# A change to a kernel

A Trainium2 kernel in Tile. Each change is traced through the code before it is run; then its result is given, and at the end why.

## The reference

~~~python
import math
import jax, jax.numpy as jnp
from jax import lax
import numpy as np
D_MODEL = 2048
BATCH = 1
SEQ = 256
DEPTH = 2
N_MIXERS = 2
CONV_WIDTH = 31
SSM_GROUP = 16
SSM_GROUPS = D_MODEL // SSM_GROUP
SSM_STATE = 64
D_FF = 4 * D_MODEL
N_CONV_LAYERS = (DEPTH + 1) // 2
N_SSM_LAYERS = DEPTH // 2
EPS = 1e-6
DT_MIN = 1e-3
DT_MAX = 1e-1
kernel_name = "interleaved_conformer_conv_s5_hybrid"
def rms_norm(x, g):
    xf = x.astype(jnp.float32)
    y = xf * lax.rsqrt(jnp.mean(xf * xf, axis=-1, keepdims=True) + EPS)
    return (y * g.astype(jnp.float32)).astype(x.dtype)
def layer_norm(x, g, b):
    xf = x.astype(jnp.float32)
    mu = jnp.mean(xf, axis=-1, keepdims=True)
    xc = xf - mu
    var = jnp.mean(xc * xc, axis=-1, keepdims=True)
    y = xc * lax.rsqrt(var + EPS) * g.astype(jnp.float32) + b.astype(jnp.float32)
    return y.astype(x.dtype)
def conv_module(h, w_in, b_in, dw, dw_b, ln_g, ln_b, w_out, b_out):
    u = h @ w_in + b_in
    a, gate = jnp.split(u, 2, axis=-1)
    v = a * jax.nn.sigmoid(gate)
    v = lax.conv_general_dilated(
        v, dw[:, None, :], window_strides=(1,),
        padding=[(CONV_WIDTH - 1, 0)],
        dimension_numbers=("NWC", "WIO", "NWC"),
        feature_group_count=D_MODEL) + dw_b
    v = layer_norm(v, ln_g, ln_b)
    v = jax.nn.silu(v)
    return v @ w_out + b_out
def ssm_module(h, lam_re, lam_im, log_dt, b_re, b_im, c_re, c_im, d_skip, w_glu):
    f32 = jnp.float32
    bsz, L, _ = h.shape
    u = h.astype(f32).reshape(bsz, L, SSM_GROUPS, SSM_GROUP)
    dt = jnp.exp(log_dt.astype(f32))[:, None]
    lr = lam_re.astype(f32)
    li = lam_im.astype(f32)
    mag = jnp.exp(lr * dt)
    ab_re = mag * jnp.cos(li * dt)
    ab_im = mag * jnp.sin(li * dt)
    nr = ab_re - 1.0
    ni = ab_im
    den = lr * lr + li * li
    k_re = ((nr * lr + ni * li) / den)[..., None]
    k_im = ((ni * lr - nr * li) / den)[..., None]
    br = b_re.astype(f32)
    bi = b_im.astype(f32)
    bb_re = k_re * br - k_im * bi
    bb_im = k_re * bi + k_im * br
    bu_re = jnp.einsum("blgc,gpc->blgp", u, bb_re)
    bu_im = jnp.einsum("blgc,gpc->blgp", u, bb_im)
    a_re = jnp.broadcast_to(ab_re, bu_re.shape)
    a_im = jnp.broadcast_to(ab_im, bu_im.shape)
    def combine(e1, e2):
        a1r, a1i, b1r, b1i = e1
        a2r, a2i, b2r, b2i = e2
        return (a2r * a1r - a2i * a1i,
                a2r * a1i + a2i * a1r,
                a2r * b1r - a2i * b1i + b2r,
                a2r * b1i + a2i * b1r + b2i)
    _, _, s_re, s_im = lax.associative_scan(combine, (a_re, a_im, bu_re, bu_im), axis=1)
    y = (jnp.einsum("blgp,gcp->blgc", s_re, c_re.astype(f32))
         - jnp.einsum("blgp,gcp->blgc", s_im, c_im.astype(f32)))
    y = y.reshape(bsz, L, D_MODEL) + d_skip.astype(f32) * h.astype(f32)
    y = jax.nn.gelu(y).astype(h.dtype)
    z = y @ w_glu
    val, gate = jnp.split(z, 2, axis=-1)
    return val * jax.nn.sigmoid(gate)
def mlp(h, w_up, w_down):
    a = jax.nn.relu(h @ w_up)
    return (a * a) @ w_down
def setup_inputs(seed: int = 0) -> dict:
    key = jax.random.key(seed)
    ks = jax.random.split(key, 24)
    f32 = jnp.float32
    D, NC, NS, G, P, C = D_MODEL, N_CONV_LAYERS, N_SSM_LAYERS, SSM_GROUPS, SSM_STATE, SSM_GROUP
    def nrm(k, shape, scale):
        return jax.random.normal(k, shape, f32) * scale
    x = jax.random.normal(ks[0], (BATCH, SEQ, D), f32)
    mix_norm = 1.0 + nrm(ks[1], (DEPTH, D), 0.02)
    conv_w_in = nrm(ks[2], (NC, D, 2 * D), D ** -0.5)
    conv_b_in = nrm(ks[3], (NC, 2 * D), 0.02)
    conv_dw = nrm(ks[4], (NC, CONV_WIDTH, D), CONV_WIDTH ** -0.5)
    conv_dw_b = nrm(ks[5], (NC, D), 0.02)
    conv_ln_g = 1.0 + nrm(ks[6], (NC, D), 0.02)
    conv_ln_b = nrm(ks[7], (NC, D), 0.02)
    conv_w_out = nrm(ks[8], (NC, D, D), D ** -0.5)
    conv_b_out = nrm(ks[9], (NC, D), 0.02)
    ssm_lambda_re = -0.5 + nrm(ks[10], (NS, G, P), 0.01)
    ssm_lambda_im = (math.pi * jnp.arange(P, dtype=f32))[None, None, :] + nrm(ks[11], (NS, G, P), 0.01)
    ssm_log_dt = jax.random.uniform(ks[12], (NS, G), f32, math.log(DT_MIN), math.log(DT_MAX))
    ssm_b_re = nrm(ks[13], (NS, G, P, C), (2 * C) ** -0.5)
    ssm_b_im = nrm(ks[14], (NS, G, P, C), (2 * C) ** -0.5)
    ssm_c_re = nrm(ks[15], (NS, G, C, P), P ** -0.5)
    ssm_c_im = nrm(ks[16], (NS, G, C, P), P ** -0.5)
    ssm_d = 1.0 + nrm(ks[17], (NS, D), 0.1)
    ssm_w_glu = nrm(ks[18], (NS, D, 2 * D), D ** -0.5)
    mlp_norm = 1.0 + nrm(ks[19], (DEPTH, D), 0.02)
    mlp_w_up = nrm(ks[20], (DEPTH, D, D_FF), D ** -0.5)
    mlp_w_down = nrm(ks[21], (DEPTH, D_FF, D), D_FF ** -0.5)
    final_norm = 1.0 + nrm(ks[22], (D,), 0.02)
    return {"x": x, "mix_norm": mix_norm,
            "conv_w_in": conv_w_in, "conv_b_in": conv_b_in, "conv_dw": conv_dw,
            "conv_dw_b": conv_dw_b, "conv_ln_g": conv_ln_g, "conv_ln_b": conv_ln_b,
            "conv_w_out": conv_w_out, "conv_b_out": conv_b_out,
            "ssm_lambda_re": ssm_lambda_re, "ssm_lambda_im": ssm_lambda_im,
            "ssm_log_dt": ssm_log_dt, "ssm_b_re": ssm_b_re, "ssm_b_im": ssm_b_im,
            "ssm_c_re": ssm_c_re, "ssm_c_im": ssm_c_im, "ssm_d": ssm_d,
            "ssm_w_glu": ssm_w_glu, "mlp_norm": mlp_norm, "mlp_w_up": mlp_w_up,
            "mlp_w_down": mlp_w_down, "final_norm": final_norm}
def reference(x, mix_norm, conv_w_in, conv_b_in, conv_dw, conv_dw_b, conv_ln_g, conv_ln_b,
              conv_w_out, conv_b_out, ssm_lambda_re, ssm_lambda_im, ssm_log_dt, ssm_b_re,
              ssm_b_im, ssm_c_re, ssm_c_im, ssm_d, ssm_w_glu, mlp_norm, mlp_w_up,
              mlp_w_down, final_norm):
    for i in range(DEPTH):
        h = rms_norm(x, mix_norm[i])
        j = i // N_MIXERS
        if i % N_MIXERS == 0:
            x = x + conv_module(h, conv_w_in[j], conv_b_in[j], conv_dw[j], conv_dw_b[j],
                                conv_ln_g[j], conv_ln_b[j], conv_w_out[j], conv_b_out[j])
        else:
            x = x + ssm_module(h, ssm_lambda_re[j], ssm_lambda_im[j], ssm_log_dt[j],
                               ssm_b_re[j], ssm_b_im[j], ssm_c_re[j], ssm_c_im[j],
                               ssm_d[j], ssm_w_glu[j])
        h = rms_norm(x, mlp_norm[i])
        x = x + mlp(h, mlp_w_up[i], mlp_w_down[i])
    return rms_norm(x, final_norm)
_drawn_inputs = setup_inputs
def setup_inputs(seed=0):
    import zlib
    import numpy as np
    out = dict(_drawn_inputs(seed))
    spreads = {}
    factors = {'mix_norm': 3.939,
     'conv_b_in': 4.318,
     'conv_ln_g': 3.927,
     'conv_ln_b': 4.791,
     'conv_b_out': 2.819,
     'ssm_lambda_re': 200.0,
     'ssm_log_dt': 24.584,
     'ssm_b_re': 28.112,
     'ssm_b_im': 29.056,
     'ssm_c_re': 27.32,
     'ssm_c_im': 28.224,
     'final_norm': 22.314,
     'conv_dw_b': 5.63,
     'mlp_norm': 4.579,
     'ssm_lambda_im': 8.0,
     'ssm_d': 6.454}
    for name, (base, spread) in spreads.items():
        noise = np.random.default_rng([zlib.crc32(name.encode()), seed]).standard_normal(out[name].shape)
        drawn = base * np.exp(spread * noise) if base else spread * noise
        out[name] = __import__('jax').numpy.asarray(drawn.astype(out[name].dtype))
    for name, factor in factors.items():
        out[name] = (out[name] * factor).astype(out[name].dtype)
    return out
~~~

## The kernel

This version passes the check below. Parts that the changes do not touch are left out, as marked.

~~~python
from contextlib import ExitStack, nullcontext
from functools import partial
import math
import concourse.bass as bass
import concourse.tile as tile
from concourse import mybir
from concourse.masks import make_identity
from concourse._compat import with_exitstack
F32 = mybir.dt.float32
F32R = mybir.dt.float32r
I32 = mybir.dt.int32
AF = mybir.ActivationFunctionType
ALU = mybir.AluOpType
AX = mybir.AxisListType.X
PSUM = bass.MemoryType.PSUM
DRAM = bass.MemoryType.DRAM
P = 128
EPS = 1e-6
D = 2048
T = 256
KB = D // P
NB = T // P
NS = D // 512
TAPS = 31
PAD = TAPS - 1
G, ST, GC = 128, 64, 16
CH = 8
# ... lines 28 to 34 stand in the diff
        self.tc, self.nc, self.a = tc, tc.nc, a
        self.out = out[0].rearrange("(b p) c -> p b c", p=P)
        self.DF = a["mlp_w_up"].shape[2]
        pool = lambda name, bufs, **k: ctx.enter_context(tc.tile_pool(name=name, bufs=bufs, **k))
        self.const = pool("const", 1)
        self.w = pool("w", 3)
        self.blk = pool("blk", 6)
        self.tmp = pool("tmp", 4)
        self.small = pool("small", 2)
        self.acc = pool("acc", 2, space=PSUM)
        self.ms = pool("ms", 4, space=PSUM)
        self.dram = pool("dram", 1, space=DRAM)
        self.ctx = ctx
        self.t4_guard = tc.tile_pool(name="quad", bufs=6)
        self.quad = self.t4_guard.__enter__()
        self.wide = self.gF = None
        self.steps = []
        self.pending = []
        self.bg = []
        self.rate = self.credit = 0
        self.raws, self.parts, self.also = {}, {}, {}
        self.loaded = 0
        self.fetched = None
        self.barrier = self.lo_gate = None
        self.paced = False
        self.before_load = {}
        self.widen_from = 0
    def blk_tile(self, shape, dt=F32, name="blk"):
        return self.blk.tile(shape, dt, tag="blk", name=name)
    def t4(self, shape, name="t4"):
        return self.quad.tile(shape, F32, tag="t4", name=name)
    def t2(self, shape, name="t2"):
        return self.tmp.tile(shape, F32, tag="t2", name=name, bufs=3)
    def bank(self, shape, name="bank"):
        return self.ms.tile(shape, F32, tag="ms", name=name)
    def acc2(self, name="acc"):
        return self.acc.tile([P, 2, 512], F32, tag="acc", name=name)
    def add(self, view, shape, consume, pre=None):
        self.steps.append((view, shape, consume, pre))
    def add_chain(self, view, chain, consume=None):
        self.steps.append((view, chain, consume, "x"))
    def add_f(self, w2d, k0, c0, consume, pre=None):
        self.add(w2d[k0 * P:(k0 + 8) * P, c0:c0 + 256].rearrange("(k p) n -> p k n", p=P), [P, 8, 256], consume, pre)
    def add_t(self, w2d, k0, c0, consume, pre=None):
        self.add(w2d[k0 * P:(k0 + 4) * P, c0:c0 + 512].rearrange("(k p) n -> p k n", p=P), [P, 4, 512], consume, pre)
    def fetch(self, out, in_):
        with self.behind(self.fetched) if self.fetched is not None else nullcontext():
            self.fetched = self.nc.sync.dma_start(out=out, in_=in_)
    def load(self, i, half=None):
        view, shape, _, pre = self.steps[i]
        for kind in self.before_load.pop(i, ()):
            self.table(*kind)
        self.loaded = i + 1
        chain = None
        if view is None:
            return
        if pre == "x":
            chain, shape = shape, [P, 4, 512]
            if i >= self.widen_from and self.wide is None:
                self.widen()
        nk = shape[1] // 2
        for hf in (0, 1) if half is None else (half,):
            k = slice(hf * nk, hf * nk + nk)
            size = [P, nk] + list(shape[2:])
            if chain is not None:
                if hf in chain:
                    self.nc.gpsimd.dma_start(out=chain[hf], in_=view[:, k], accum_op=ALU.add)
                    continue
                raw = chain[hf] = self.sum_tile(size)
            else:
                raw = self.raws[2 * i + hf] = self.w.tile(size, F32, tag="raw", name="raw", bufs=6)
            if chain is not None:
                self.nc.gpsimd.dma_start(out=raw, in_=view[:, k])
            elif len(shape) == 4:
                for j in range(shape[2]):
                    self.fetch(raw[:, :, j, :], view[:, k, j, :])
            else:
                self.fetch(raw, view[:, k])
    def sum_tile(self, size):
        return self.t4(size, name="sum") if self.wide is None else self.wide.tile(size, F32, tag="wd", name="sum")
# ... lines 115 to 126 left out
        hi = self.w.tile(list(sl.shape), F32R, tag="hi", name="hi", bufs=4)
        lo = self.w.tile(list(sl.shape), F32R, tag="lo", name="lo", bufs=4)
        with self.tc.high_priority(offset=URGENT if urgent else 0):
            self.nc.scalar.activation(hi, sl, AF.Copy)
            eng = self.nc.gpsimd if i in self.pool_lo else self.nc.vector
            if self.barrier is not None and h == 2 * self.barrier + 2:
                self.low_late = lambda: eng.tensor_tensor(out=lo, in0=sl, in1=hi.bitcast(F32), op=ALU.subtract)
                self.parts[h] = (hi, lo)
                return None
            with self.behind(self.lo_gate) if self.lo_gate is not None else nullcontext():
                ins = eng.tensor_tensor(out=lo, in0=sl, in1=hi.bitcast(F32), op=ALU.subtract)
            self.lo_gate = None
            add = ins
            for to, first in self.also.get(i, ()):
                if first is not None:
                    to[half] = self.sum_tile(list(sl.shape))
                with self.behind(add):
                    add = self.tt(to[half], sl, (to if first is None else first)[half], ALU.add)
            if i in self.pool_lo:
                self.pool_ins = ins
            else:
                self.lo_ins = ins
        self.parts[h] = (hi, lo)
        return ins
    def after(self, n, fn):
        self.pending.append([n, fn])
    def tick(self):
        for e in self.pending:
            e[0] -= 1
        due = [e for e in self.pending if e[0] <= 0]
        self.pending = [e for e in self.pending if e[0] > 0]
        for e in due:
            e[1]()
    def pop_bg(self, budget):
        self.credit += budget
        while self.credit > 0 and self.bg:
            c, fn = self.bg.pop(0)
            with self.behind(self.lo_ins) if self.paced else nullcontext():
                fn()
            self.credit -= c
        if not self.bg:
            self.credit = 0
    def flush(self):
        self.pop_bg(1e9)
        self.credit = 0
    def run_steps(self):
        n = 2 * len(self.steps)
        ns = 0
        for h in range(n):
            i, half = divmod(h, 2)
            _, _, consume, pre = self.steps[i]
            if i == self.barrier and half == 0:
                self.barrier = None
                self.presplit = ns
                pre()
                pre, ns = None, self.presplit
            while self.loaded < min(len(self.steps), i + 4):
                self.load(self.loaded)
            while ns < min(n, h + 4, n if self.barrier is None else 2 * self.barrier + 3):
                self.split(ns)
                ns += 1
            if half == 0 and callable(pre):
                pre()
            if consume is None:
                continue
            hi, lo = self.parts.pop(h)
            consume(hi, lo, half)
            self.tick()
            self.pop_bg(self.rate)
        while self.pending:
            self.tick()
    def keep_warm(self, n, after, ps=None):
        ps = self.bank([P, P], name="warm") if ps is None else ps
        with self.behind(after):
            for _ in range(n):
                ins = self.nc.tensor.matmul(ps, lhsT=self.ident, rhs=self.ident, start=True, stop=True)
        return ins
    def mm_f(self, accs, xT, hi, lo, k0, first, last):
        mm = self.nc.tensor.matmul
        cs = [slice(m * P, (m + 1) * P) for m in range(2)]
# ... lines 207 to 212 stand in the diff
        for kk in range(4):
            x = xT(k0 + kk)
            for m in range(2):
                c = slice(m * P, (m + 1) * P)
                mm(accs[m], lhsT=hi[:, kk, c], rhs=x[:, 0, :], start=first and kk == 0, stop=False)
                mm(accs[m], lhsT=hi[:, kk, c], rhs=x[:, 1, :], start=False, stop=False)
                mm(accs[m], lhsT=lo[:, kk, c], rhs=x[:, 0, :], start=False, stop=last and kk == 3)
    def mm_t(self, acc, act, hi, lo, first, last):
        mm = self.nc.tensor.matmul
        for kk in range(2):
            ak = act(kk)
            for b in range(NB):
                t = slice(b * P, (b + 1) * P)
                mm(acc[:, b, :], lhsT=ak[:, 0, t], rhs=hi[:, kk, :], start=first and kk == 0, stop=False)
                mm(acc[:, b, :], lhsT=ak[:, 0, t], rhs=lo[:, kk, :], start=False, stop=False)
                self.mm_last = mm(acc[:, b, :], lhsT=ak[:, 1, t], rhs=hi[:, kk, :], start=False, stop=last and kk == 1)
    def mm_b(self, acc, act, hi, lo, b, c, first, last):
        mm = self.nc.tensor.matmul
        for kk in range(2):
            ak = act(kk, b)
            mm(acc, lhsT=ak[:, 0, :], rhs=hi[:, kk, c], start=first and kk == 0, stop=False)
            mm(acc, lhsT=ak[:, 0, :], rhs=lo[:, kk, c], start=False, stop=False)
            self.mm_last = mm(acc, lhsT=ak[:, 1, :], rhs=hi[:, kk, c], start=False, stop=last and kk == 1)
    def hsplit(self, raw, hi, lo):
        ins = self.nc.scalar.activation(hi, raw, AF.Copy)
        self.low = self.nc.vector.tensor_tensor(out=lo, in0=raw, in1=hi.bitcast(F32), op=ALU.subtract)
        return ins
    def new_hT(self):
        self.hT2 = [self.blk_tile([P, 8, 2, T], F32R, name="hT") for _ in range(2)]
    def hT(self, k):
        return self.hT2[k // 8][:, k % 8]
    def to_features(self, src, g, k0, n):
        nc = self.nc
        for k in range(k0, k0 + n, 2):
            ps = self.bank([P, 2, T], name="xt")
            for kk in range(2):
                for b in range(NB):
                    nc.tensor.transpose(ps[:, kk, b * P:(b + 1) * P], src[:, b, (k + kk) * P:(k + kk + 1) * P], self.ident)
            for kk in range(2):
                gk = g[:, k + kk:k + kk + 1]
                h = self.hT(k + kk)
                nc.scalar.activation(h[:, 0, :], ps[:, kk, :], AF.Copy, scale=gk)
                nc.vector.scalar_tensor_tensor(out=h[:, 1, :], in0=ps[:, kk, :], scalar=gk,
                                               in1=h[:, 0, :].bitcast(F32), op0=ALU.mult, op1=ALU.subtract)
    def sumsq(self, ssq, n, both=False):
        for b in range(NB):
            junk = self.t2([P, 512], name="junk")
            x, acc = self.x[:, b, n * 512:(n + 1) * 512], ssq[:, b, n:n + 1]
            if both and b == 1:
                self.nc.vector.scalar_tensor_tensor(out=junk, in0=x, scalar=1.0, in1=x, op0=ALU.mult, op1=ALU.mult,
                                                    accum_out=acc)
            else:
                self.sq = self.nc.scalar.activation(junk, x, AF.Square, accum_out=acc)
    def new_ssq(self):
        return self.small.tile([P, NB, NS], F32, tag="ssq", name="ssq")
    def rstd_tok(self, ssq):
        ss = self.small.tile([P, NB], F32, tag="ss", name="ss")
        self.nc.vector.tensor_reduce(out=ss, in_=ssq, axis=AX, op=ALU.add)
        return self.pow_rstd(ss, 1.0 / D)
    def pow_rstd(self, ss, scale):
        nc = self.nc
        m = self.small.tile([P, NB], F32, tag="ssm", name="ssm")
        nc.vector.tensor_scalar(out=m, in0=ss, scalar1=scale, scalar2=EPS, op0=ALU.mult, op1=ALU.add)
        r = self.small.tile([P, NB], F32, tag="rstd", name="rstd")
        self.pow_ins = nc.gpsimd.tensor_tensor(out=r, in0=m, in1=self.mhalf, op=ALU.pow)
        return r
    def square_rstd(self, ssq):
        nc = self.nc
        ss = self.small.tile([P, NB], F32, tag="ss", name="ss")
        nc.vector.tensor_reduce(out=ss, in_=ssq, axis=AX, op=ALU.add)
        self.ts(ss, ss, 1.0 / D, ALU.mult, EPS, ALU.add)
        r2 = self.small.tile([P, 2, NB], F32, tag="r2", name="r2")
        nc.vector.reciprocal(out=r2[:, 0], in_=ss)
        self.ts(r2[:, 1], r2[:, 0], -1.0, ALU.mult)
        self.r2 = lambda b, sub=0: r2[:, sub, b:b + 1]
    def bcast_tok(self, col, copy=True):
        nc = self.nc
        dg = self.small.tile([P, T], F32, tag="dg", name="dg")
        self.dg = nc.vector.tensor_scalar(out=dg[:, 0:P], in0=self.ident, scalar1=col[:, 0:1], scalar2=None, op0=ALU.mult)
        nc.scalar.activation(dg[:, P:T], self.ident, AF.Copy, scale=col[:, 1:2])
# ... lines 293 to 301 left out
        m0 = self.small.tile([KB, P], F32, tag="dg", name="m0")
        nc.scalar.dma_start(out=m0, in_=a["mix_norm"][0].rearrange("(k p) -> k p", p=P))
        self.x = const.tile([P, NB, D], F32, name="x")
        xv = a["x"][0].rearrange("(b p) c -> p b c", p=P)
        for n in range(NS):
            s = slice(n * 512, (n + 1) * 512)
            self.fetch(self.x[:, :, s], xv[:, :, s])
            self.load(n // 2, n % 2)
        self.ident = const.tile([P, P], F32, name="ident")
        make_identity(nc, self.ident)
        self.ones = const.tile([P, P], F32, name="ones")
        nc.vector.memset(self.ones, 1.0)
        self.mhalf = const.tile([P, NB], F32, name="mhalf")
        nc.vector.memset(self.mhalf, -0.5)
        self.mix0 = const.tile([P, KB], F32, name="mix0")
        ps = self.bank([P, KB], name="mt")
        nc.tensor.transpose(ps, m0, self.ident[0:KB, 0:KB])
        nc.vector.tensor_copy(out=self.mix0, in_=ps)
        self.new_hT()
        ssq = self.new_ssq()
        for n in range(NS):
            self.to_features(self.x, self.mix0, 4 * n, 4)
        for n in range(NS):
            self.sumsq(ssq, n, True)
        self.rstdB = self.bcast_tok(self.rstd_tok(ssq))
        v2 = [self.blk_tile([P, 8 * VW + 1024], name="vT") for _ in range(2)]
        self.vT2 = [v[:, 0:8 * VW].rearrange("p (k x) -> p k x", x=VW) for v in v2]
        rest = [v[:, 8 * VW:] for v in v2]
        self.dw = rest[0][:, 0:512].rearrange("p (k j) -> p k j", j=32)
        self.shift, self.q4 = rest[0][:, 512:512 + T], rest[0][:, 768:896]
        self.ga = rest[1]
        dwr = self.blk_tile([P, D + P], name="dwr")
        rows, dwr = dwr[:, D:], dwr[0:TAPS, 0:D]
        self.vcol = {}
        r = 0
        for name, ap in (("b_in", a["conv_b_in"][0]), ("dw_b", a["conv_dw_b"][0]),
                         ("ln_g", a["conv_ln_g"][0]), ("ln_b", a["conv_ln_b"][0]),
                         ("mlp0", a["mlp_norm"][0]), ("mlp1", a["mlp_norm"][1])):
            n = ap.shape[0] // P
            with self.behind(self.pow_ins):
                nc.gpsimd.dma_start(out=rows[r:r + n, :], in_=ap.rearrange("(k p) -> k p", p=P))
            self.vcol[name] = (r, n)
            r += n
        with self.behind(self.pow_ins):
            nc.gpsimd.dma_start(out=dwr, in_=a["conv_dw"][0])
        ps = self.bank([P, 512], name="vt")
        nc.tensor.transpose(ps[:, 0:r], rows[0:r, :], self.ident[0:r, 0:r])
        self.vecs = const.tile([P, P], F32, name="vecs")
        nc.vector.tensor_copy(out=self.vecs[:, 0:r], in_=ps[:, 0:r])
        ps = self.bank([P, KB, 32], name="dwt")
        for k in range(KB):
            nc.tensor.transpose(ps[:, k, 0:TAPS], dwr[:, k * P:(k + 1) * P], self.ident[0:TAPS, 0:TAPS])
        nc.vector.memset(self.dw[:, :, TAPS:32], 0.0)
        nc.vector.tensor_copy(out=self.dw[:, :, 0:TAPS], in_=ps[:, :, 0:TAPS])
        self.m32 = const.tile([P, 32], F32, name="m32")
        nc.vector.tensor_reduce(out=self.m32, in_=self.ident.rearrange("p (q c) -> p c q", c=32), axis=AX, op=ALU.add)
        nc.vector.memset(self.q4, 0.0)
        for q in range(4):
            nc.vector.memset(self.q4[32 * q:32 * q + 1, :], 1.0)
        for v in self.vT2:
            nc.gpsimd.memset(v[:, :, 0:PAD], 0.0)
            nc.gpsimd.memset(v[:, :, PAD + T:VW], 0.0)
    def packed_taps(self):
        nc = self.nc
        n = len(PACKED)
        self.R = self.blk_tile([P, 3, 4, T + 28], name="R")
        self.wpk = self.blk_tile([P, n, 32, 32], name="wpk")
        self.sqs = {}
        def prep():
            dp = self.t2([P, n, 4, 8], name="dp")
            for r in range(4):
                for g in range(4):
                    nc.scalar.activation(dp[32 * r:32 * r + 32, :, g, :],
                                         self.dw[32 * g:32 * g + 32, PACKED[0]:, r::4], AF.Copy)
            for i in range(n):
                self.after(1 + 8 * i, lambda i=i: block(dp[:, i], i))
        def block(dp, i):
            with self.behind(self.pool_ins):
                nc.gpsimd.tensor_tensor(
                    out=self.wpk[:, i], in0=dp.rearrange("p g q -> p (g q)").unsqueeze(2).broadcast_to([P, 32, 32]),
                    in1=self.m32.unsqueeze(1).broadcast_to([P, 32, 32]), op=ALU.mult)
        self.after(16, prep)
        for i in range(NS):
            self.after(20 + 8 * i, lambda i=i: self.add_b_out(i))
    def add_b_out(self, n):
        nc = self.nc
        s = slice(n * 512, (n + 1) * 512)
        bo = self.t2([P, 512], name="bo")
        nc.gpsimd.dma_start(out=bo, in_=self.a["conv_b_out"][:, s].broadcast_to([P, 512]))
        with self.behind(self.pool_ins):
            nc.gpsimd.tensor_tensor(out=self.x[:, :, s], in0=self.x[:, :, s],
                                    in1=bo.unsqueeze(1).broadcast_to([P, NB, 512]), op=ALU.add)
    def behind(self, ins):
        return self.tc.issue_after(getattr(ins, "ins", ins))
    def vec(self, name):
        r, n = self.vcol[name]
        return self.vecs[:, r:r + n]
    def conv_in(self):
        w = self.a["conv_w_in"][0].rearrange("(k p) (h c) -> p k h c", p=P, h=2)
        self.fed = set()
        self.tail = []
        self.stat = None
        st = {}
        for c in range(KB):
            for kc in range(2):
                def consume(hi, lo, half, c=c, kc=kc):
                    if kc == 0 and half == 0:
                        st["acc"] = self.acc2()
                    A = st["acc"][:, :, 0:T]
                    hi, lo = (t.rearrange("p k h c -> p k (h c)") for t in (hi, lo))
                    self.mm_g([A[:, 0], A[:, 1]], self.hT, hi, lo, kc * 8 + half * 4,
                              kc == 0 and half == 0, kc == 1 and half == 1)
                    if kc == 1 and half == 1:
                        self.gate(c, A)
                if c >= 2:
                    self.pool_lo.add(len(self.steps))
                self.add(w[:, kc * 8:(kc + 1) * 8, :, c * P:(c + 1) * P], [P, 8, 2, P], consume)
    def vb(self, c):
        return self.vT2[c // 8][:, c % 8, :]
    def cblk(self, c):
        return self.vb(c)[:, PAD:PAD + T]
    def cblks(self, c, n):
        return self.vT2[c // 8][:, c % 8:c % 8 + n, PAD:PAD + T]
    def gate(self, c, A):
        nc = self.nc
        b_in = self.vec("b_in")
        t = self.ga[:, c % 2 * T:c % 2 * T + T]
        with self.tc.high_priority(offset=URGENT):
            nc.vector.tensor_tensor(out=A, in0=A, in1=self.rstdB.broadcast_to([P, 2, T]), op=ALU.mult)
            nc.scalar.activation(t, A[:, 1, :], AF.Sigmoid, bias=b_in[:, KB + c:KB + c + 1])
            nc.vector.scalar_tensor_tensor(out=self.cblk(c), in0=A[:, 0, :], scalar=b_in[:, c:c + 1], in1=t,
                                           op0=ALU.add, op1=ALU.mult)
        if c in PACKED:
            self.depthwise_packed(c)
        else:
            self.depthwise(c)
    def depthwise_packed(self, c):
        nc = self.nc
        i = PACKED.index(c)
        R = self.R[:, i % 3]
        last = c == KB - 1
        if last:
            for g in range(4):
                for r in range(4):
                    o = R[32 * r:32 * r + 32, g, :]
                    v = self.vb(c)[32 * g:32 * g + 32, r:r + T + 28]
                    with self.tc.high_priority(offset=URGENT):
                        if r % 2:
                            nc.scalar.activation(o, v, AF.Copy)
                        else:
                            nc.vector.tensor_copy(out=o, in_=v)
        else:
            vd = self.dram.tile([P, VW], F32, name=f"vd{i}")
            nc.scalar.dma_start(out=vd, in_=self.vb(c))
            def fetch():
                for r in range(4):
                    nc.scalar.dma_start(out=R[32 * r:32 * r + 32],
                                        in_=vd.rearrange("(g c) t -> c g t", g=4)[:, :, r:r + T + 28])
            self.after(1, fetch)
        def products(ps, q0, q1):
            for q in range(q0, q1):
                for g in range(4):
                    nc.tensor.matmul(ps[32 * g:32 * g + 32, :], lhsT=self.wpk[:, i, 8 * g + q, :],
                                     rhs=R[:, g, 4 * q:4 * q + T], start=q == 0, stop=q == 7, skip_group_check=True)
        def finish(ps):
            dwb = self.vec("dw_b")[:, c:c + 1]
            self.stt(self.cblk(c), ps, dwb, self.shift, ALU.add, ALU.subtract)
            if not last:
                sq = self.sqs[c] = self.t2([P, T], name="sq")
                self.sq = nc.scalar.activation(sq, self.cblk(c), AF.Square)
        def feed(c):
            sq = self.sqs.pop(c)
            for h, v in enumerate((self.cblk(c), sq)):
                self.colsum(self.stat[:, h, :], (c,), lambda i: v, h == 0)
        def run():
            ps = self.acc2(f"pk{c}")[:, 0, 0:T] if i % 2 else self.bank([P, T], name=f"pk{c}")
            products(ps, 0, 5)
            if i:
                feed(c - 1)
            if last:
                self.ln_totals()
                warm = self.small.tile([P, 1], F32, tag="ld", name="ld")
                with self.behind(self.sq):
                    self.warm = nc.scalar.activation(warm, R[:, 0, 0:1], AF.Silu)
            products(ps, 5, 8)
            finish(ps)
        if i < 2:
            self.after(8, run)
        elif not last:
            self.tail.append(run)
        else:
            while self.pending:
                self.tick()
            for f in self.tail:
                f()
            run()
    def depthwise(self, c):
        tap = lambda j: (self.vb(c)[:, j:j + T], self.dw[:, c, j:j + 1])
        acc = self.bank([P, T], name="cv")
        v, w = tap(0)
        self.nc.scalar.activation(acc, v, AF.Identity, scale=w, bias=self.vec("dw_b")[:, c:c + 1])
        for j in range(1, TAPS):
            v, w = tap(j)
            self.stt(self.cblk(c) if j == TAPS - 1 else acc, v, w, acc, ALU.mult, ALU.add)
        self.ln_feed(c)
    def colsum(self, out, cs, src, first):
        mm = self.nc.tensor.matmul
        for i, c in enumerate(cs):
            q = c % 4
            mm(out[32 * q:32 * q + 32], lhsT=self.ones[:, 0:32], rhs=src(i), start=first and c < 4, stop=True,
               skip_group_check=True)
    def ln_feed(self, c):
        self.fed.add(c)
        if self.stat is None:
            self.stat = self.bank([P, 2, T], name="stat")
        g = range(c // 4 * 4, c // 4 * 4 + 4)
        if not all(i in self.fed for i in g):
            return
        if c < EARLY:
            self.colsum(self.stat[:, 0, :], g, lambda i: self.cblk(g[i]), True)
            self.after(2, self.ln_shift)
        else:
            self.after(2, lambda: self.centre(g[0], 4))
    def ln_shift(self):
        nc = self.nc
        t = self.t2([P, T], name="raw")
        nc.scalar.activation(t, self.stat[:, 0, :], AF.Copy)
        ps = self.bank([P, T], name="mean")
        nc.tensor.matmul(ps, lhsT=self.q4, rhs=t, start=True, stop=True)
        nc.vector.tensor_scalar(out=self.shift, in0=ps, scalar1=1.0 / (EARLY * P), scalar2=None, op0=ALU.mult)
        for c in range(0, EARLY, 4):
            self.centre(c, 4)
    def centre(self, c, n):
        nc = self.nc
        v = self.cblks(c, n)
        nc.vector.tensor_tensor(out=v, in0=v, in1=self.shift.unsqueeze(1).broadcast_to([P, n, T]), op=ALU.subtract)
        sq = self.t4([P, n, T], name="sq")
        nc.scalar.activation(sq, v, AF.Square)
        cs = range(c, c + n)
        self.colsum(self.stat[:, 0, :], cs, lambda i: self.cblk(cs[i]), True)
        self.colsum(self.stat[:, 1, :], cs, lambda i: sq[:, i, :], False)
    def ln_totals(self):
        nc = self.nc
        mm = nc.tensor.matmul
        sb = self.t2([P, 2, T], name="stat")
        nc.scalar.activation(sb[:, 0, :], self.stat[:, 0, :], AF.Copy)
        self.ts(sb[:, 1, :], self.stat[:, 1, :], EPS * D / 4, ALU.add)
        self.tot = self.bank([P, T], name="tot")
        self.lst = self.bank([P, 2, NB], name="lst")
        for i in range(2):
            for b in range(NB):
                mm(self.lst[:, i, b:b + 1], lhsT=sb[:, i, b * P:(b + 1) * P], rhs=self.q4[:, 0:1], start=i == b == 0,
                   stop=False, skip_group_check=True)
        self.sb = sb[:, 0, :]
    def ln_finish(self):
        nc = self.nc
        mm = nc.tensor.matmul
        tot, lst = self.tot, self.lst
        c = self.cblk(KB - 1)
        sq = self.t2([P, T], name="sq")
        nc.scalar.activation(sq, c, AF.Square)
        with self.tc.high_priority(offset=URGENT):
            for i, t in enumerate((c, sq)):
                for b in range(NB):
                    ins = mm(lst[:, i, b:b + 1], lhsT=t[:, b * P:(b + 1) * P], rhs=self.ones[:, 0:1], start=False,
                             stop=True, skip_group_check=True)
        with self.behind(ins):
            mm(tot, lhsT=self.q4, rhs=self.sb, start=True, stop=False)
            ins = mm(tot, lhsT=self.ones, rhs=c, start=False, stop=True)
        self.keep_warm(3, ins)
        s2 = self.small.tile([P, NB], F32, tag="ld2", name="ld2")
        nc.scalar.activation(s2, lst[:, 0, :], AF.Square)
        var = self.small.tile([P, NB], F32, tag="lv", name="lv")
        self.stt(var, lst[:, 1, :], float(D), s2, ALU.mult, ALU.subtract)
        rt = self.small.tile([P, NB], F32, tag="rstd", name="rstd")
        nc.gpsimd.tensor_tensor(out=rt, in0=var, in1=self.mhalf, op=ALU.pow)
        r = self.bcast_tok(rt, False)
        self.keep_warm(9, self.bc)
        self.sT = []
        lng, lnb = self.vec("ln_g"), self.vec("ln_b")
        def centred(k):
            self.stt(self.cblks(k, 2), self.cblks(k, 2), float(D), tot.unsqueeze(1).broadcast_to([P, 2, T]),
                     ALU.mult, ALU.subtract)
        centred(0)
        with self.behind(self.dg):
            centred(2)
            centred(4)
        for k0 in range(0, KB, 2):
            if k0 % 8 == 0:
                self.sT.append(self.blk_tile([P, 8, 2, T], F32R, name="sT"))
            for k, n in ((0, 1), (1, 1)) if k0 == 0 else ((k0, 2),):
                z = self.t2([P, n, T], name="z")
                ins = nc.vector.tensor_tensor(out=z, in0=self.cblks(k, n), in1=r[:, 0:1, :].broadcast_to([P, n, T]),
                                              op=ALU.mult)
                for m in range(n):
                    nc.scalar.activation(z[:, m, :], z[:, m, :], AF.Silu, scale=lng[:, k + m:k + m + 1],
                                         bias=lnb[:, k + m:k + m + 1])
                kk = k % 8
                self.hsplit(z, self.sT[-1][:, kk:kk + n, 0, :], self.sT[-1][:, kk:kk + n, 1, :])
            if k0 + 6 < KB:
                with self.behind(ins):
                    centred(k0 + 6)
    def conv_out(self):
        w = self.a["conv_w_out"][0]
# ... lines 606 to 612 left out
        for n in range(NS):
            for kc in range(4):
                def consume(hi, lo, half, n=n, kc=kc):
# ... lines 616 to 621 left out
                    self.mm_t(st["acc"], lambda kk: self.sT[kc // 2][:, k0 + kk], hi, lo,
# ... lines 623 to 637 left out
    def feed(self, n, ssq, g):
        self.sumsq(ssq, n)
        self.after(2, lambda: self.to_features(self.x, self.vec(g), 4 * n, 4))
        if n == NS - 1:
            self.after(4, lambda: self.square_rstd(ssq))
# ... lines 643 to 679 left out
    def mlp(self, layer, last_slice, last_block, hooks=None):
# ... lines 681 to 683 left out
        def squares(s, k0):
            if formed(s):
                return lambda kk, b: rT[s][k0 // 4][:, k0 // 2 % 2, :, 2 * kk + 1 - b, :]
            return lambda kk, b: rT[s][:, k0 + kk, :, b * P:(b + 1) * P]
# ... lines 688 to 729 left out
        def down(s, only=None, part=None):
            for n in range(NS):
# ... lines 732 to 734 left out
                for kc in range(2) if part is None else (part,):
                    def consume(hi, lo, half, n=n, kc=kc):
# ... lines 737 to 742 left out
                        if not formed(s):
                            self.mm_t(acc, lambda kk: rT[s][:, k0 + kk], hi, lo,
# ... lines 745 to 922 left out
    def ssm_prep(self):
# ... lines 924 to 972 left out
        def base():
# ... lines 974 to 1021 left out
            kk = s["k"]
            kr, ki = kk[:, 0, :], kk[:, 1, :]
# ... lines 1024 to 1131 left out
        def ctrans(k):
            for i in range(2):
                ps = self.bank([P, 4, P], name="ct")
                for kk in range(4):
                    nc.tensor.transpose(ps[:, kk, :], s["cr"][:, k + kk, i:i + 2, :].rearrange("p i x -> p (i x)"), self.ident)
# ... lines 1137 to 1190 left out
    def ssm_slice(self, n):
# ... lines 1192 to 1208 left out
        elif n == 2:
            self.after(4, loads)
# ... lines 1211 to 1230 left out
        if n < 2:
            self.after(4, lambda: chunks(self.late if n else None))
# ... lines 1233 to 1396 left out
    def glu(self):
# ... lines 1398 to 1519 left out
        for i, (n, B) in enumerate(order):
            for h in (1, 0):
                def consume(hi, lo, half, n=n, B=B, h=h, i=2 * i + 1 - h):
# ... lines 1523 to 1533 left out
                    with self.behind(ins) if ins is not None else nullcontext():
                        self.mm_t(st[h], lambda kk: self.yT[B // 2][:, k0 + kk], hi, lo, first, last)
# ... lines 1536 to 1638 left out
~~~

## The check

Each version is built for the chip and then run in the instruction-level simulator with its race detector on. The run must end, and the outputs must be finite and agree with the reference within bounds. A version can fail by a data race, a semaphore race, a deadlock, NaN or inf, wrong values, a read of memory that it has not written, or a refusal by the build. The simulator fills memory that was never written with NaN and refuses most reads of bytes that still belong to an earlier tile. Tile gives a tile its slot at its first write; tiles of one tag take their slots in the order in which the code first writes them, while other ready work may be reordered; a deadlock over slots is found when the kernel is built. The race detector takes semaphore waits and drains, with what follows from them, as order. Queue order serves between TensorE's matmuls and transposes, except in the row-tile case below; on another engine it does not order a compute instruction's write after an earlier compute instruction's read, whatever the distance. It also counts as data races, when nothing orders them, two engines on one PSUM bank and 32-partition quadrant, reads included; two matmuls from different row tiles of one tiling mode into one bank and quadrant; and two Pool instructions in which different Q7 cores both read or both write the same 16 partitions, the cores being counted from each operand's start partition. A wait on an engine's compute instruction covers its earlier compute instructions. Most reads of SBUF or PSUM bytes last written under another tensor's name are refused, padding included.

## Change 1, to the kernel above

~~~diff
--- before.py
+++ after.py
@@ -28,7 +28,7 @@
 VW = PAD + T + 2
 NQ = 4
 EARLY = 4
-PACKED = (12, 13, 14, 15)
+PACKED = (13, 14, 15)
 URGENT = 300
 class Trunk:
     def __init__(self, ctx, tc, a, out):
@@ -207,6 +207,8 @@
         for kk in range(4):
             for m in range(2):
                 mm(accs[m], lhsT=hi[:, kk, cs[m]], rhs=xT(k0 + kk), start=first and kk == 0, stop=False)
+        for kk in range(4):
+            for m in range(2):
                 mm(accs[m][:, 0:T], lhsT=lo[:, kk, cs[m]], rhs=xT(k0 + kk)[:, 0, :], start=False, stop=last and kk == 3)
     def mm_g(self, accs, xT, hi, lo, k0, first, last):
         mm = self.nc.tensor.matmul
~~~

### Trace

1. The diff, hunk by hunk.
   - `PACKED = (13, 14, 15)` drops block 12. It alters `n` in `packed_taps`, the shapes of `wpk` and `dp`, the index `i` in `depthwise_packed`, the `R` slot `i % 3`, the choice between tag "acc" and tag "ms", and the branch in `gate` for c=12.
   - `mm_f` gets a second `kk` loop, so that all `hi` matmuls precede all `lo` matmuls on `accs[0..1]`.

2. Second hunk. Is an accumulation group broken? Before, the order per kk was hi m0, lo m0, hi m1, lo m1; now there are eight hi matmuls, then eight lo ones. The first matmul on each `accs[m]` is still hi kk=0 with `start=first and kk == 0`, spanning all columns that lo later touches, and lo adds into columns 0:T. The last is still lo kk=3 with `stop=last`. The Trainium skill says matmuls start and complete in program order, so the sums differ only in rounding order. Closed.

3. Shapes after the first hunk. `n`=3. `dp` is [128,3,4,8]; the source `self.dw[32g:32g+32, 13:, r::4]` is [32,3,8] (KB=16, 32 taps by 4) and matches `dp[32r.., :, g, :]`. `wpk` is [128,3,32,32] with i=0..2, so every index is written by `block`. Both tiles only shrink.

4. Schedule of the packed blocks. Each c has four consumes and one tick after each.
   - c=13 (i=0) takes `R[:,0]`, and `self.after(8, run)` fires after the third consume of c=15, before that block's gate.
   - c=14 (i=1) takes `R[:,1]` and also goes to `after(8, run)`, because `i < 2`. It is drained by `while self.pending: self.tick()` at c=15. `self.tail` stays empty.
   - c=15 (i=2) takes `R[:,2]`, filled by the 16 copies.
   The order is run 13, run 14, run 15. Does `feed(c - 1)` find its square? Run 14 pops `sqs[13]`, run 15 pops `sqs[14]`; each was set by the preceding `finish`. Closed.

5. PSUM slots. pk13 is an "ms" bank, pk14 an "acc" slot, pk15 an "ms" bank. Around run 15 the "ms" tiles are `stat`, pk15, `lst`, then `tot`, whose first write comes in `ln_finish`. Does a cycle form among four slots? `stat` is last read in `ln_totals`, and pk15 is read by `finish`, which waits on no later "ms" tile. Nothing printed closes a loop. The inner body of `bcast_tok` is left out.

6. Block 12 now takes `self.depthwise(c)`: the accumulator is `self.bank([P, T], name="cv")`, taps 0..30 use `self.dw[:, 12, j]`, which `dwr` fills for all 16 blocks, and the result lands in `cblk(12)` with `dw_b` included. No operand is unwritten. It then calls `self.ln_feed(12)`.

7. What does `ln_feed(12)` do? `self.fed.add(12)`, then `g = range(12, 16)`, then `if not all(i in self.fed for i in g): return`. Only `depthwise` calls `ln_feed` in the printed lines; blocks 13, 14 and 15 go through `depthwise_packed`, which never adds to `fed`. The test therefore fails at c=12 and is never tried again for that group. `centre(12, 4)` is not scheduled.

8. Does another path account for block 12? `feed(c - 1)` runs only `if i:`, so it covers 13 (from i=1) and 14 (from i=2). `ln_finish` adds block 15. `centre` covers 0, 4 and 8. In the unchanged version c=12 was i=0: its `finish` subtracted `self.shift`, and run 13 fed its sums. Now neither happens.

9. Numeric effect. `stat` lacks 128 of 2048 channels in the sum and in the squares, yet `ln_finish` still uses `float(D)` for 2048. Variance falls by roughly 1/16, so the reciprocal deviation grows by about 3 % for all channels. Besides, `cblk(12)` keeps its unshifted value while `tot` belongs to shifted blocks, so `centred(12)` leaves an extra `shift` times D in it. The squared statistics remain positive in practice, since fifteen blocks contribute properly, so `pow` stays finite. The error enters `conv_out` in every token and is carried on by the residual.

10. Weighing. The matmul reorder, the shapes, slots and the new timing of run 14 close. The missing statistics and shift of block 12 hold on every schedule and yield finite, wrong layer-norm outputs at the percent level, far coarser than the hi/lo split kernel aims at. The riskiest unknown is how wide the bounds are. Forecast: wrong values.

Verdict before the run: it gives wrong values (chance of passing: 4 in 100).

### Result

The version gave wrong values.

~~~text
output 0 (1, 256, 2048): relative error 2.322e-02 (under 2e-2 is asked for); farthest at (0, 124, 1078): -33.73078918457031 for -22.45734405517578
~~~

## Trying a fix

Steps 7 to 9 found it: the relative error 2.322e-02, with -33.73 for -22.46, fits block 12 missing from `stat` and left unshifted. The group test in `ln_feed` must wait only for blocks outside `PACKED` and centre just those; narrowing `PACKED` stays.

~~~diff
--- before.py
+++ after.py
@@ -517,5 +517,5 @@
         if self.stat is None:
             self.stat = self.bank([P, 2, T], name="stat")
-        g = range(c // 4 * 4, c // 4 * 4 + 4)
+        g = [i for i in range(c // 4 * 4, c // 4 * 4 + 4) if i not in PACKED]
         if not all(i in self.fed for i in g):
             return
@@ -524,5 +524,5 @@
             self.after(2, self.ln_shift)
         else:
-            self.after(2, lambda: self.centre(g[0], 4))
+            self.after(2, lambda: self.centre(g[0], len(g)))
     def ln_shift(self):
         nc = self.nc
~~~

For block 12 the list is `[12]`, so `centre(12, 1)` runs during block 13: it subtracts `shift` and adds both sums to `stat` without a start flag, before `ln_totals`. Groups 0, 4 and 8 keep four blocks. The new risk is one later "t4" tile, which must come before the left-out `widen`; the loads then reach only steps of `conv_in`, so that looks safe. A second numeric fault hidden under the first is less likely. Chance of passing: 88 in 100.

The patched version passed the check.

The run confirms that centring block 12 alone through `centre(12, 1)` brings the values within bounds; the patched version was not run on a chip. The patch cures the fault and gives up nothing of either hunk. The forecast's bound on "t4" and `widen` rests partly on left-out lines. `g[0], len(g)` assumes adjacent blocks, and `ln_shift` still centres four with `EARLY * P`, so a `PACKED` reaching below `EARLY` would need mending there.

## Why change 1 failed

The deciding rule comes from the code: `ln_feed` counts whole groups of four, and only blocks that come through `depthwise` can complete one. Before the change `PACKED` was exactly the group 12 to 15, so no block of a mixed group ever asked.

The omission is arithmetic in the program, so a chip would compute wrong values too (not run).

The trace in hindsight. The forecast of wrong values was right. Step 7 decided it, with step 8 showing that no other path feeds block 12.

The result settles the doubt about the width of the bounds: the error exceeds 2e-2 narrowly. Step 5 left the body of `bcast_tok` open; the run ended with values, so no slot cycle formed. Step 9's "roughly 1/16" and "about 3 %" are estimates for equal block variances. The reorder in `mm_f` also stands in the patched version, which agrees with step 2.

To carry over. When a constant moves a block between two code paths, check that the new path's group condition can still be met, and that each block enters the shared sums exactly once before they are used with the full channel count.
